# A change to a kernel

A Trainium2 kernel in raw Bass. Each change is traced through the code before it is run; then its result is given, and at the end why.

## The inputs

From the reference program:

~~~python
D_MODEL = 1024
BATCH = 1
SEQ = 512
DEPTH = 2
GRID_W = 64
CTX_LEN = 256
N_EVEN = (DEPTH + 1) // 2
N_ODD = DEPTH // 2
EPS = 1e-6
ML_HEADS = 4
ML_DK = 64
ML_DV = 128
ML_CHUNK = 64
SC_WIDTH = D_MODEL // 2
CONV_K = 3
HYB_SIZES = (ML_HEADS * ML_DK, ML_HEADS * ML_DK, ML_HEADS * ML_DV, ML_HEADS * ML_DV, 4 * ML_HEADS, SC_WIDTH, SC_WIDTH, SC_WIDTH)
HYB_IN = sum(HYB_SIZES)
HYB_OUT = ML_HEADS * ML_DV + SC_WIDTH
ATT_HEADS = 16
KV_HEADS = 4
HEAD_DIM = 64
ATT_IN = (ATT_HEADS + 2 * KV_HEADS) * HEAD_DIM
Q_BLOCK = 128
ROPE_THETA = 10000.0
MLP_HIDDEN = 4 * D_MODEL
MEM_LEN = 256
ROPE_THETA_2 = 500000.0
MLA_HEADS = 8
MLA_NOPE = 64
MLA_ROPE = 32
MLA_V = 64
MLA_Q_LORA = 384
MLA_KV_LORA = 256
DIFF_HEADS = 8
DIFF_D = 64
DIFF_ROT = DIFF_D // 4
MEM_HEADS = 4
MEM_HD = 128
N_BRANCH = 3
D_FF = 4 * D_MODEL
DEEPNORM_ALPHA = (2 * DEPTH) ** 0.25
DEEPNORM_BETA = (8 * DEPTH) ** -0.25
LN_EPS = 1e-5
MLA_OUT = MLA_HEADS * MLA_V
DIFF_QK = DIFF_HEADS * 2 * DIFF_D
def setup_inputs(seed=0):
    out = dict(first_inputs(seed))
    for name, value in second_inputs(seed + 1).items():
        if name != "x":
            out[name + "_2"] = value
    return out
def setup_inputs(seed=0):
    import zlib
    import numpy as np
    out = dict(_drawn_inputs(seed))
    spreads = {}
    factors = {'mlstm_norm_g': 5.931,
     'q_norm_g': 8.0,
     'k_norm_g': 8.0,
     'b_gate_2': 8.0,
     'mla_q_norm_2': 8.0,
     'mla_kv_norm_2': 8.0,
     'mla_w_uq_2': 3.527,
     'diff_lambda_2': 5.394,
     'diff_subln_2': 8.0}
    for name, (base, spread) in spreads.items():
        noise = np.random.default_rng([zlib.crc32(name.encode()), seed]).standard_normal(out[name].shape)
        drawn = base * np.exp(spread * noise) if base else spread * noise
        out[name] = __import__('jax').numpy.asarray(drawn.astype(out[name].dtype))
    for name, factor in factors.items():
        out[name] = (out[name] * factor).astype(out[name].dtype)
    return out
~~~

## The kernel

This version passes the check below. Parts that the changes do not touch are left out, as marked.

~~~python
from contextlib import ExitStack, contextmanager
import concourse.bass as bass
from concourse import mybir
F32, F32R, I32 = mybir.dt.float32, mybir.dt.float32r, mybir.dt.int32
ACT, ALU, AXX = mybir.ActivationFunctionType, mybir.AluOpType, mybir.AxisListType.X
P = 128
D, KT = 1024, 8
CTX, SEQ = 256, 512
TOK = CTX + SEQ
HALF = TOK // 2
X0 = CTX
# ... lines 12 to 19 stand in the diff
PARTS = ((0, CTX, 1), (X0, SEQ, 0))
class Count:
    def __init__(self, credit=0):
        self.base, self.k = credit, 0
# ... lines 24 to 29 stand in the diff
        self.at, self.count, self.uses = 0, Count(), [Count() for _ in range(4)]
    def take(self, pe):
        b = self.at % 4
        self.at += 1
        pe.wait_ge(self.free[b], self.uses[b].next())
        return b
    def look(self, eng):
        b = self.at % 4
        self.at += 1
        eng.wait_ge(self.done, self.count.next())
        return b
    def skip(self, n=1):
        self.at += n
        self.count.next(n)
@contextmanager
def repeat(eng, trips, tiles, n_tiles, counts=(), chain=None):
    shape = ((1, n_tiles),) if isinstance(n_tiles, int) else n_tiles
    if tiles.free is None:
        pairs = [(tiles.count, sum(t * n for t, n in shape))]
    else:
        pairs = [(tiles.uses[b], sum(t * ((n - b + 3) // 4) for t, n in shape)) for b in range(4)]
    pairs += list(counts)
    if chain:
        pairs.append((chain[1], chain[2]))
    starts = [(c.base, c.k) for c, _ in pairs]
    tiles.at = 0
    eng.sem_inc(tiles.entered, 1)
    with eng.Fori(0, trips) as i:
        for (c, s), (b, k) in zip(pairs, starts):
            c.base, c.k = b + k + i * s, 0
        yield i
        if chain:
            eng.wait_ge(chain[0], chain[1].base + chain[1].k)
            assert chain[1].k < chain[2], chain[1].k
            eng.sem_inc(chain[0], chain[2] - chain[1].k)
            chain[1].k = chain[2]
        for c, s in pairs:
            assert c.k == s, (c.k, s, [x is c for x, _ in pairs].index(True), len(pairs))
    tiles.at = 0
    for (c, s), (b, k) in zip(pairs, starts):
        c.base, c.k = b, k + trips * s
def build(nc, a, out, n_blocks, extra):
    with ExitStack() as ctx:
        def sb(name, shape, dt=F32):
            return ctx.enter_context(nc.sbuf_tensor(name, shape, dt))
        def sem(name):
            return ctx.enter_context(nc.semaphore(name))
        psum = ctx.enter_context(nc.psum_tensor("psum", [P, 8, 512], F32))
        X = sb("X", [P, KT, TOK])
        Hh, Hl = sb("Hh", [P, KT, TOK], F32R), sb("Hl", [P, KT, TOK], F32R)
        Gh, Gl = sb("Gh", [P, KT, TOK], F32R), sb("Gl", [P, KT, TOK], F32R)
        raw = sb("raw", [P, 2, WORDS])
        Wh, Wl = sb("Wh", [P, 2, WORDS], F32R), sb("Wl", [P, 2, WORDS], F32R)
        M = sb("M", [P, 4096])
        hand = sb("hand", [P, 2, 512])
        Ph, Pl = sb("Ph", [P, 2, 512], F32R), sb("Pl", [P, 2, 512], F32R)
        Qh, Ql = sb("Qh", [P, 512], F32R), sb("Ql", [P, 512], F32R)
        Kh, Kl = sb("Kh", [P, TOK], F32R), sb("Kl", [P, TOK], F32R)
        Vh, Vl = sb("Vh", [P, 6, P], F32R), sb("Vl", [P, 6, P], F32R)
        diag = sb("diag", [P, 4, P], F32R)
        S0, S1 = sb("S0", [P, 512]), sb("S1", [P, 512])
# ... lines 91 to 102 stand in the diff
        arow = M[:, 3328:4096]
        w_landed = [sem("w_landed0"), sem("w_landed1")]
        w_high, w_low = sem("w_high"), sem("w_low")
        tile_done = sem("tile_done")
        bank_free = [sem(f"bank_free{b}") for b in range(4)]
        acc_done, acc_free = sem("acc_done"), sem("acc_free")
        handed, hand_free = sem("handed"), sem("hand_free")
        v_chain, a_chain = sem("v_chain"), sem("a_chain")
        for_pe, for_act = sem("for_pe"), sem("for_act")
# ... lines 112 to 149 stand in the diff
        @block.gpsimd
        def _(pool):
            pool.sem_inc(w_low, 2)
            with pool.Fori(0, n_blocks // 2) as i:
                for s in range(2):
# ... lines 155 to 161 stand in the diff
                            ("qg", 1), ("kg", 1), ("inv", 2), ("sign", 2))),
                     (LVEC, (("b_gate", 24), ("mla_q", 3), ("mla_kv", 2), ("subln", 1), ("ln1_g", 8), ("ln1_b", 8),
                             ("ln2_g", 8), ("ln2_b", 8), ("lam", 4), ("lam0", 1), ("lam1", 1)))):
    at = 0
    for name, width in items:
# ... lines 167 to 169 left out
NVEC, NLVEC = VEC[None], LVEC[None]
# ... lines 171 to 189 left out
def act_program(nc, block, v, n_blocks, extra):
    X, M, hand, raw, Wh, psum, vec, lvec, sc, tab = (v[n] for n in ("X", "M", "hand", "raw", "Wh", "psum", "vec", "lvec", "sc", "tab"))
    S0, S1, D32 = v["S0"], v["S1"], v["D32"]
    handed, hand_free, a_chain, for_act = v["handed"], v["hand_free"], v["a_chain"], v["for_act"]
    @block.scalar
    def _(act):
        tiles = Tiles(v["tile_done"], v["loops_entered"])
        blocks, landed = [0], [Count(), Count()]
        slots, given, wants, own = [0], Count(), Count(), Count()
        p_slot, pv = [0], Count()
        def next_weights():
            s = blocks[0] % 2
            blocks[0] += 1
            act.wait_ge(v["w_landed"][s], landed[s].next(16))
            act.activation(Wh[:, s], raw[:, s], ACT.Copy).then_inc(v["w_high"], 1)
        def give(src, func, n, p=slice(0, P), pieces=None, **kw):
            s = slots[0] % 2
            slots[0] += 1
            act.wait_ge(hand_free, given.next())
# ... lines 209 to 213 left out
        def from_bank(b, n, func, p=slice(0, P), **kw):
            give(psum[p, b, 0:n], func, n, p, **kw)
        def loop(trips, n_tiles, n_blocks, n_hand, n_wants, n_pv=0):
            assert n_blocks % 2 == 0 and (n_hand + n_pv) % 2 == 0
            counts = [(landed[0], 8 * n_blocks), (landed[1], 8 * n_blocks), (given, n_hand), (wants, n_wants), (pv, n_pv)]
            return repeat(act, trips, tiles, n_tiles, counts)
        def used(n=1):
            for _ in range(n):
# ... lines 222 to 234 stand in the diff
            shift = 0 if which == 0 else 3
            for i, (t0, n, k) in enumerate((t0, n, k) for t0, n in segs for k in range(KT)):
                act.wait_ge(for_act, wants.next())
                for lo, hi, c in parts_of(t0, n):
                    last = act.activation(v["Hh"][:, k, lo:hi], tab[:, i % 2 * SEQ + lo - t0:i % 2 * SEQ + hi - t0],
                                          ACT.Identity, bias=v["mod"][:, 6 * layer + shift, k, c:c + 1])
                last.then_inc(handed, 1)
        def shifted_layer_norm(bcol, to_h):
            for k in range(KT):
                act.wait_ge(for_act, wants.next())
                T, bias = M[:, k * SEQ:(k + 1) * SEQ], v["lvec"][:, bcol + k:bcol + k + 1]
                if to_h:
                    act.activation(v["Hh"][:, k, X0:TOK], T, ACT.Identity, bias=bias)
                act.activation(X[:, k, X0:TOK], T, ACT.Identity, bias=bias).then_inc(handed, 1)
# ... lines 249 to 258 left out
        def attend(nk, keys_per, scale, ahead=None):
# ... lines 260 to 262 left out
            for kt in range(nk):
                b = tiles.look(act)
                act.wait_ge(v["acc_done"], pv.next())
# ... lines 266 to 269 left out
                act.activation(hand[:, s], psum[:, b, :], ACT.Exp, scale=scale).then_inc(handed, 1)
# ... lines 271 to 274 left out
            last.then_inc(handed, 1)
        def last_weights():
            if extra:
                act.wait_ge(v["w_low"], n_blocks - extra + 1)
                next_weights()
# ... lines 280 to 289 stand in the diff
            act.wait_ge(for_act, wants.next())
            act.activation(tab[0:4, 0:TOK], tab[0:4, 0:TOK], ACT.Exp, scale=-1.0).then_inc(a_chain, 1)
            act.wait_ge(a_chain, own.next())
            give(tab[0:4, 0:512], ACT.Ln, 512, slice(0, 4), bias=sc[0:4, 62:63])
            give(tab[0:4, 512:TOK], ACT.Ln, TOK - 512, slice(0, 4), bias=sc[0:4, 62:63])
# ... lines 295 to 303 stand in the diff
                    act.wait_ge(for_act, wants.next())
                    for d in dirs:
                        lo, hi, dg = ml_range(group, kt, d)
                        S, j = (S0, 0) if d == "f" else (S1, 1)
                        bias = dict(bias=v["acol"][:, j, kt, h:h + 1])
# ... lines 309 to 316 left out
                    tiles.skip(1)
                    pv.next(len(dirs))
                act.wait_ge(for_act, wants.next())
                for j in range(2):
                    give(psum[:, 6 + j, 0:n], ACT.Abs, n)
# ... lines 322 to 333 stand in the diff
        shifted_rms(ALL_SEGS, 0, 1)
        mlp(ALL_SEGS)
        norm(ALL_SEGS)
        shifted_rms(ALL_SEGS, 1, 0)
        act.wait_ge(for_act, wants.next())
        act.dma_start(M[:, 0:1024], v["a"]["axial"]).then_inc(v["layer_loaded"], 16)
# ... lines 340 to 358 left out
        act.wait_ge(for_act, wants.next())
        act.dma_start(M[:, 0:512].bitcast(I32), v["a"]["pos"]).then_inc(v["layer_loaded"], 16)
        for j in range(2):
            for t in (2 * j + 1, 2 * j):
                act.wait_ge(for_act, wants.next())
                act.activation(tab[:, t * 512:(t + 1) * 512], S0[:], ACT.Sin).then_inc(v["sines"], 1)
        act.wait_ge(for_act, wants.next())
# ... lines 366 to 374 left out
def second_act(act, v, tiles, used, give, from_bank, loop, norm, mlp, attend, sums, shifted_layer_norm, wants):
    lvec, sc, psum = v["lvec"], v["sc"], v["psum"]
# ... lines 377 to 386 left out
    for _ in range(6):
# ... lines 388 to 390 left out
        from_bank(tiles.look(act), SEQ, ACT.Sqrt, scale=1.0 / n, bias=sc[:, 60:61])
    with loop(4, 24, 2, 0, 0, 8):
        for _ in range(2):
# ... lines 394 to 399 left out
        from_bank(tiles.look(act), SEQ, ACT.Sqrt, scale=1.0 / 128, bias=sc[:, 61:62])
    def diff_head(first=False, last=False):
        def ahead(c):
# ... lines 403 to 406 left out
            if c == 0 and not first:
                act.wait_ge(v["for_act"], wants.next())
# ... lines 409 to 417 left out
        for _ in range(2):
# ... lines 419 to 423 left out
        for _ in range(2):
# ... lines 425 to 431 left out
    norm(X_SEGS, mean=True)
    shifted_layer_norm(LVEC["ln1_b"], True)
    mlp(X_SEGS)
    norm(X_SEGS, mean=True)
    shifted_layer_norm(LVEC["ln2_b"], False)
def pe_program(nc, block, v, n_blocks):
    Hh, Hl, Gh, Gl, Wh, Wl = (v[n] for n in ("Hh", "Hl", "Gh", "Gl", "Wh", "Wl"))
    Ph, Pl, Qh, Ql, Kh, Kl, Vh, Vl = (v[n] for n in ("Ph", "Pl", "Qh", "Ql", "Kh", "Kl", "Vh", "Vl"))
    psum, S0, S1, M, tab, diag, onesr = (v[n] for n in ("psum", "S0", "S1", "M", "tab", "diag", "onesr"))
    ones, bones, ident, rot0, rot1, rot2 = (v[n] for n in ("ones", "bones", "ident", "rot0", "rot1", "rot2"))
    @block.tensor
    def _(pe):
        tiles = Tiles(v["tile_done"], v["loops_entered"], v["bank_free"])
        n_block, low, ready, acc = [0], Count(2), Count(), Count()
        p_slot = [0]
        def weights(width=P):
            s = n_block[0] % 2
            n_block[0] += 1
            pe.wait_ge(v["w_low"], low.next())
            return tuple(w[:, s].rearrange("p (k m) -> p k m", m=width) for w in (Wh, Wl))
        def loop(trips, n_tiles, n_blocks, n_ready, n_acc=0):
            return repeat(pe, trips, tiles, n_tiles, [(low, n_blocks), (ready, n_ready), (acc, n_acc)])
        def wait_ready(n=1):
            pe.wait_ge(v["for_pe"], ready.next(n))
# ... lines 456 to 459 left out
        def project(w, cols, act, t0, n, per_k=None, ks=range(KT), m=P):
            b = tiles.take(pe)
            for k in ks:
                if per_k:
                    wait_ready(per_k)
                mm = mm3(psum[0:m, b, 0:n], (w[0][:, k, cols], w[1][:, k, cols]),
                         (act[0][:, k, t0:t0 + n], act[1][:, k, t0:t0 + n]), k == ks[0], k == ks[-1])
            mm.then_inc(v["tile_done"], 1)
        def project_tokens(w, cols, act_tile, token_tiles, ks=range(KT)):
            b = tiles.take(pe)
            n = cols.stop - cols.start
            for i, tt in enumerate(token_tiles):
                for k in ks:
                    mm = mm3(psum[:, b, i * n:(i + 1) * n], (act_tile(0, k, tt), act_tile(1, k, tt)),
                             (w[0][:, k, cols], w[1][:, k, cols]), k == ks[0], k == ks[-1])
            mm.then_inc(v["tile_done"], 1)
        def exact(dst_rows, n, lhsT, rhs):
            b = tiles.take(pe)
            pe.matmul(psum[0:dst_rows, b, 0:n], lhsT, rhs, start=True, stop=True).then_inc(v["tile_done"], 1)
        H, G = (Hh, Hl), (Gh, Gl)
        def stats(segs, mean=False):
# ... lines 481 to 497 left out
        def attend(rows, nk, keys_per, accs, wait_acc=True, ahead=None):
            width = nk * P // keys_per
            for qb in range(4):
                for c in range(keys_per):
                    b = tiles.take(pe)
                    pe.matmul(psum[:, b, 0:width], Qh[rows, qb * P:(qb + 1) * P], Kh[rows, c * width:(c + 1) * width],
                              start=True, stop=True).then_inc(v["tile_done"], 1)
# ... lines 505 to 507 left out
            def scores(kt):
# ... lines 509 to 511 left out
                pe.matmul(psum[:, b, :], onesr[:], diag[:].rearrange("p b q -> p (b q)"), start=False,
                          stop=True).then_inc(v["tile_done"], 1)
            for kt in range(min(2, nk)):
                scores(kt)
            for kt in range(nk):
# ... lines 517 to 519 left out
                if kt == 0 and wait_acc:
                    pe.wait_ge(v["acc_free"], acc.next())
# ... lines 522 to 525 left out
                mm = mm3(psum[:, accs[0], :], val, (Ph[:, s], Pl[:, s]), first, last)
                if len(accs) == 2:
                    pe.matmul(psum[:, accs[1], :], onesr[:], Ph[:, s], start=first, stop=False)
                    mm = pe.matmul(psum[:, accs[1], :], onesr[:], Pl[:, s], start=False, stop=last)
                mm.then_inc(v["acc_done"], 1)
        def h_tokens(part, k, tt):
# ... lines 532 to 553 stand in the diff
            project(w, slice(0, P), H, t0, n, per_k=1)
        for d in range(2):
            wait_ready()
            b = tiles.take(pe)
            for tt in range(6):
# ... lines 559 to 571 stand in the diff
                for d in range(2):
                    exact(P, n, v["selh"][0:4, :], M[0:4, d * TOK + g0:d * TOK + g0 + n])
                pend = []
                started = set()
                steps = ML_KEYS[group]
                total = sum(len(dirs) for _, dirs in steps)
                pe.wait_ge(v["acc_free"], acc.next())
                def values(kt, d, count):
# ... lines 580 to 583 left out
                    lo, hi, _ = ml_range(group, kt, d)
# ... lines 585 to 590 left out
                for kt, dirs in steps + ((None, ""),):
                    if kt is not None:
                        b = tiles.take(pe)
                        keys = slice(kt * P, (kt + 1) * P)
                        mm3(psum[:, b, 0:n], (Kh[0:64, keys], Kl[0:64, keys]), (q7[0][:, g0:g0 + n], q7[1][:, g0:g0 + n]),
                            True, True).then_inc(v["tile_done"], 1)
# ... lines 597 to 600 left out
                for d in range(2):
                    exact(P, n, v["selh"][0:4, :], M[0:4, (2 + d) * TOK + g0:(2 + d) * TOK + g0 + n])
            wait_ready()
            for j in range(2):
                exact(P, HALF, ones, tab[:, 1280 + j * HALF:1280 + (j + 1) * HALF])
            for _ in range(4):
# ... lines 607 to 612 stand in the diff
            for t0, n in ALL_SEGS:
                project(w, slice(0, P), G, t0, n)
        stats(ALL_SEGS)
        wait_ready(2 * KT)
        mlp(ALL_SEGS)
# ... lines 618 to 650 left out
        with loop(2, SECOND_TILES, 162, SECOND_READY, 4 + 8 + 4):
# ... lines 652 to 665 left out
            with loop(4, 24, 2, 2 * 7, 1):
                for e in range(2):
# ... lines 668 to 672 left out
                    for k in range(3):
                        mm = mm3(psum[0:96, b, :], (uq[0][:, k], uq[1][:, k]), cq[k], k == 0, k == 2)
                    mm.then_inc(v["tile_done"], 1)
                    b = tiles.take(pe)
                    out = psum[:, b, :].rearrange("p (a t) -> p a t", a=2)
                    for k in range(2):
                        mm = mm3(out, (ukv[0][:, k], ukv[1][:, k]), ckv[k], k == 0, k == 1)
                    mm.then_inc(v["tile_done"], 1)
# ... lines 681 to 736 left out
        for _ in range(2 if paired else 1):
# ... lines 738 to 746 left out
def dve_program(nc, block, v, a, out):
    X, M, tab, hand, psum, S0, S1 = (v[n] for n in ("X", "M", "tab", "hand", "psum", "S0", "S1"))
    Hh, Hl, Gh, Gl, Kh, Kl, Qh, Ql, Vh, Vl, Ph, Pl = (v[n] for n in ("Hh", "Hl", "Gh", "Gl", "Kh", "Kl", "Qh", "Ql", "Vh", "Vl", "Ph", "Pl"))
    vec, lvec, mod, sc, ident, ones, diag, acol = (v[n] for n in ("vec", "lvec", "mod", "sc", "ident", "ones", "diag", "acol"))
    D32, selh, masks, arow = v["D32"], v["selh"], v["masks"], v["arow"]
    chain_sem = v["v_chain"]
    @block.vector
    def _(dve):
        tiles = Tiles(v["tile_done"], v["loops_entered"])
        chain, took, pv = Count(), Count(), Count()
        slot, p_slot = [0], [0]
        A = sc[:, 0:16]
        def do(ins):
            ins.then_inc(chain_sem, 1)
            dve.wait_ge(chain_sem, chain.next())
        def tt(dst, x, y, op):
            do(dve.tensor_tensor(dst, x, y, op))
        def ts(dst, x, s0, op0, s1=None, op1=None):
            do(dve.tensor_scalar(dst, x, s0, s1, op0, op1) if op1 else dve.tensor_scalar(dst, x, s0, None, op0))
        def stt(dst, x, s, y, op0, op1):
            do(dve.scalar_tensor_tensor(out=dst, in0=x, scalar=s, in1=y, op0=op0, op1=op1))
        def cp(dst, x):
            do(dve.tensor_copy(dst, x))
# ... lines 770 to 775 left out
        def take(n, p=slice(0, P)):
            dve.wait_ge(v["handed"], took.next())
            s = slot[0] % 2
            slot[0] += 1
            return hand[p, s, 0:n]
        def give_back():
            dve.sem_inc(v["hand_free"], 1)
        def look():
            b = tiles.look(dve)
            return b
        def free(b):
            dve.sem_inc(v["bank_free"][b], 1)
        def for_pe():
            dve.sem_inc(v["for_pe"], 1)
        def for_act():
            dve.sem_inc(v["for_act"], 1)
        def loop(trips, n_tiles, n_hand, n_pv=0, links=512):
            return repeat(dve, trips, tiles, n_tiles, [(took, n_hand), (pv, n_pv)], (chain_sem, chain, links))
        def rstd_of(dst, n, p=slice(0, P)):
            do(dve.reciprocal(dst, take(n, p)))
            give_back()
        def bank_rstd(dst, n):
# ... lines 798 to 810 stand in the diff
                    sq = take(n)
                    if k == 0:
                        cp(S[:, 0:n], sq)
                    else:
# ... lines 815 to 820 stand in the diff
                for k in range(KT + 1):
                    if k < KT:
                        for lo, hi, c in parts_of(t0, n):
                            stt(T[k % 2][:, lo - t0:hi - t0], X[:, k, lo:hi], A[:, 8 * c + k:8 * c + k + 1],
                                (S0, S1)[j][:, lo - t0:hi - t0], ALU.mult, ALU.mult)
                        for_act()
                    if k > 0:
                        dve.wait_ge(v["handed"], took.next())
                        for lo, hi, c in parts_of(t0, n):
                            stt(Hl[:, k - 1, lo:hi], T[(k - 1) % 2][:, lo - t0:hi - t0], mod[:, 6 * layer + shift, k - 1, c:c + 1],
                                Hh[:, k - 1, lo:hi].bitcast(F32), ALU.add, ALU.subtract)
                        for_pe()
        def layer_norm(gcol, bcol, to_h):
# ... lines 834 to 854 left out
            T = lambda k: M[:, k * SEQ:(k + 1) * SEQ]
            for k in range(KT + 1):
# ... lines 857 to 859 left out
                if k > 0:
                    dve.wait_ge(v["handed"], took.next())
# ... lines 862 to 888 left out
        def probabilities(n=SEQ, lo=0, hi=SEQ, times=None):
            dve.wait_ge(v["acc_done"], pv.next())
# ... lines 891 to 900 left out
        def attend(nk, keys_per, ahead=None):
            width = nk * P // keys_per
            open_bank = None
            for i in range(4 * keys_per):
                b = look()
                dve.tensor_reduce(sc[:, 20 + i:21 + i], psum[:, b, 0:width], AXX, ALU.max).then_inc(chain_sem, 1)
# ... lines 907 to 918 left out
            dve.scalar_tensor_tensor(out=diag[:], in0=ident.unsqueeze(1).broadcast_to([P, 4, P]), scalar=-1.0,
                                     in1=maxima.unsqueeze(2).broadcast_to([P, 4, P]), op0=ALU.mult,
                                     op1=ALU.mult).then_inc(v["for_pe"], 1)
            if ahead:
                ahead()
            for kt in range(nk):
# ... lines 925 to 930 left out
                dve.tensor_tensor(Pl[:, s], e, Ph[:, s].bitcast(F32), ALU.subtract).then_inc(v["for_pe"], 1)
        def reciprocal_sums():
            dve.wait_ge(v["handed"], took.next())
            do(dve.reciprocal(S0[:], S0[:]))
        def heads_of_64(tile):
# ... lines 936 to 938 left out
            dve.sem_inc(v["acc_free"], 1)
# ... lines 940 to 947 left out
        dve.wait_ge(v["loaded"], 64)
        dve.sem_inc(v["acc_done"], 2)
        dve.sem_inc(v["acc_free"], 1)
        for b in range(4):
            free(b)
# ... lines 953 to 978 stand in the diff
            for j in range(2):
                c = slice(j * HALF, (j + 1) * HALF)
                ts(f[:, c], psum[64 * d + 32:64 * d + 36, gb[j], 0:HALF], vec[0:4, VEC["gate_b"] + 2 * d + 1:VEC["gate_b"] + 2 * d + 2], ALU.add)
                ts(arow[0:4, c], psum[64 * d:64 * d + 4, gb[j], 0:HALF], vec[0:4, VEC["gate_b"] + 2 * d:VEC["gate_b"] + 2 * d + 1], ALU.add)
            stt(t0, f, -1.0, f, ALU.mult, ALU.max)
# ... lines 984 to 988 left out
            R = M[0:4, d * TOK:(d + 1) * TOK]
# ... lines 990 to 1004 left out
            for_act()
            b = look()
            cp(acol[:, d], psum[:, b, 0:24].rearrange("p (t h) -> p t h", h=4))
            free(b)
            dve.wait_ge(v["rows_done"], d + 1)
# ... lines 1010 to 1015 stand in the diff
                b = look()
                c = slice(t0_, t0_ + n)
                ts(S0[0:64, 0:n], psum[0:64, b, 0:n], 0.125, ALU.mult)
                split(Gh[0:64, 7, c], Gl[0:64, 7, c], S0[0:64, 0:n])
# ... lines 1020 to 1027 stand in the diff
                    b = look()
                    cp(S[:, 0:n], psum[:, b, 0:n])
                    free(b)
                for kt, dirs in ML_KEYS[group]:
                    for d in dirs:
                        j = "fb".index(d)
# ... lines 1034 to 1038 left out
                    for d in dirs:
                        lo, hi, _ = ml_range(group, kt, d)
# ... lines 1041 to 1045 left out
                T = tab[:, 0:n]
                for j in range(2):
# ... lines 1048 to 1056 left out
                    else:
                        tt(T, psum[:, 5, 0:n], T, ALU.mult)
                        tt(H32, H32, T, ALU.add)
                dve.sem_inc(v["acc_free"], 1)
            tt(sq, h32, h32, ALU.mult)
# ... lines 1062 to 1068 stand in the diff
                tt(hj, hj, take(HALF), ALU.mult)
                give_back()
                free(ob[j])
            split(Gh[:, h, :], Gl[:, h, :], h32)
            cu, y = tab[:, 0:TOK + 4], tab[:, TOK + 4:2 * TOK + 4]
            for j in range(2):
# ... lines 1075 to 1080 stand in the diff
                b = look()
                for lo, hi, c in parts_of(t0_, n):
# ... lines 1083 to 1088 stand in the diff
                yy = y[:, p0:p0 + pn]
                ts(yy, cu[:, off - 1:off - 1 + pn], w[0], ALU.mult)
                stt(yy, cu[:, off:off + pn], w[1], yy, ALU.mult, ALU.add)
                stt(yy, cu[:, off + 1:off + 1 + pn], w[2], yy, ALU.mult, ALU.add)
            for t0_, n in ALL_SEGS:
                b = look()
                yy = y[:, t0_:t0_ + n]
# ... lines 1096 to 1101 stand in the diff
        mlp(ALL_SEGS, 5)
        rms(ALL_SEGS, 1, 0)
        for_act()
        dve.wait_ge(v["layer_loaded"], 16)
        cosA, sinA = M[:, 0:SEQ], M[:, SEQ:2 * SEQ]
# ... lines 1107 to 1181 left out
        dve.sem_inc(v["layer_used"], 1)
        with loop(2, SECOND_TILES, 192 + 4 + 8 + 2 * KT, 8 * 4 + 16 * 4 + 4 * 2, links=8192) as l:
# ... lines 1184 to 1219 left out
            T, R = M[:, 5 * SEQ:6 * SEQ], (M[:, 6 * SEQ:7 * SEQ], M[:, 7 * SEQ:8 * SEQ])
# ... lines 1221 to 1279 left out
            def diff_head(before=None, last=False):
# ... lines 1281 to 1299 left out
                for r in (0, 64):
                    rows = slice(r, r + 64)
                    tt(S1[rows, :], psum[rows, 4, :], S0[0:64, :], ALU.mult)
                for r in (0, 64):
                    rows = slice(r, r + 64)
                    tt(hand[rows, slot[0] % 2, :], psum[rows, 6, :], S0[64:128, :], ALU.mult)
                dve.sem_inc(v["acc_free"], 1)
# ... lines 1307 to 1319 left out
            with loop(2, 18, 4, 4) as i:
                for e in range(2):
# ... lines 1322 to 1333 left out
                    dve.sem_inc(v["acc_free"], 1)
# ... lines 1335 to 1347 left out
            dve.sem_inc(v["layer_used"], 1)
# ... lines 1349 to 1352 left out
def weight_blocks(w):
    import numpy as np
    def block(m, cols, rows=slice(None), width=P):
# ... lines 1356 to 1358 left out
        return block(np.concatenate(cols, axis=1), 0)
# ... lines 1360 to 1393 left out
    for l in range(2):
# ... lines 1395 to 1418 left out
        for m in range(KT):
            yield block(w["w_out_2"][l], m * P)
        yield from mlp(w["mlp_w1_2"][l], w["mlp_w2_2"][l])
def shape_constants():
    import math
# ... lines 1424 to 1429 stand in the diff
    const[f, 3, f ^ 16] = 1.0
    rope = np.arange(16)
    const[64 + rope, 4, 80 + rope] = const[80 + rope, 4, 64 + rope] = 1.0
    for c in (0, 64):
        e = np.arange(8)
        const[c + e, 5, c + 8 + e] = const[c + 8 + e, 5, c + e] = 1.0
    masks = np.zeros((P, 2, P), np.float32)
# ... lines 1437 to 1443 left out
    axial = np.concatenate([np.cos(angle), np.sin(angle) * sign], axis=1).astype(np.float32)
    def factors(rot):
        return np.float32(500000.0) ** (-np.arange(0, rot, 2, dtype=np.float32) / np.float32(rot))
    inv2, sign2 = np.zeros((P, 2), np.float32), np.ones((P, 2), np.float32)
    inv2[64:80, 0] = inv2[80:96, 0] = factors(32)
    sign2[64:80, 0] = -1.0
    for c in (0, 64):
# ... lines 1451 to 1457 stand in the diff
    from concourse.bass_utils import run_bass_kernel_spmd
    w = {n: np.asarray(x) for n, x in inputs.items()}
    const, masks, axial, inv2, sign2, lam0 = shape_constants()
    f32 = np.float32
    vec = np.zeros((P, NVEC), f32)
# ... lines 1463 to 1481 left out
    ada = w["ada_w"].reshape(2, KT, P, 6 * KT, P).transpose(0, 3, 2, 1, 4).reshape(ADA_BLOCKS, P, WORDS)
    blocks = list(weight_blocks(w))
    extra = len(blocks) % 2
    blocks += [blocks[-1]] * (2 + extra)
    arrays = {
        "wstream": np.stack(blocks), "ada": np.ascontiguousarray(ada), "const": const, "masks": masks, "axial": axial,
        "vec": vec, "lvec": lvec,
        "xT": np.ascontiguousarray(w["x"][0].T), "ctxT": np.ascontiguousarray(w["ctx"][0].T),
# ... lines 1490 to 1496 stand in the diff
    r = run_bass_kernel_spmd(nc, [{"in_" + n: x for n, x in arrays.items()}], core_ids=[0])
    return np.ascontiguousarray(r.results[0]["out"].T)[None]
~~~

## The check

Each version is built for the chip and then run in the instruction-level simulator with its race detector on. The run must end, and the outputs must be finite and agree with the reference within bounds. A version can fail by a data race, a semaphore race, a deadlock, NaN or inf, wrong values, a read of memory that it has not written, or a refusal by the build. The simulator fills memory that was never written with NaN and refuses most reads of bytes that still belong to an earlier tile.

## Change 1, to the kernel above

~~~diff
--- before.py
+++ after.py
@@ -12,8 +12,10 @@
 EPS, LN_EPS = 1e-6, 1e-5
 ML_HEADS, ML_DV = 4, 128
 ALPHA = (2 * 2) ** 0.25
-CONST_COLS = 6 * P
+CONST_COLS = 6 * P + 2
 ADA_BLOCKS = 2 * 6 * KT
+ADA_FIRST = 2 * KT
+ADA_SLOTS = 3
 WORDS = 1024
 ALL_SEGS = ((0, HALF), (HALF, HALF))
 X_SEGS = ((X0, SEQ),)
@@ -24,6 +26,9 @@
     def next(self, n=1):
         self.k += n
         return self.base + self.k
+def ada_tiles(point):
+    q = ADA_FIRST // 2 + point
+    return (point > 0 and q - 1 < ADA_BLOCKS // 2) + (q < ADA_BLOCKS // 2)
 class Tiles:
     def __init__(self, done, entered, free=None):
         self.done, self.entered, self.free = done, entered, free
@@ -91,12 +96,16 @@
         tab = sb("tab", [P, 4 * SEQ])
         const = sb("const", [P, CONST_COLS])
         ident, ones, bones, rot0, rot1, rot2 = (const[:, i * P:(i + 1) * P] for i in range(6))
+        groups_to_rows = const[:, 6 * P:6 * P + 2]
         onesr = sb("onesr", [P, P], F32R)
         vec = sb("vec", [P, NVEC])
         lvec = sb("lvec", [P, NLVEC])
         mod = sb("mod", [P, 12, KT, 2])
         sc = sb("sc", [P, 64])
         acol = sb("acol", [P, 2, 6, 4])
+        silu = sb("silu", [P, KT, 32])
+        ada_sum = sb("ada_sum", [P, 2, 2 * P])
+        stage = sb("stage", [P, ADA_SLOTS, WORDS])
         D32 = tab[:, 1280:1536].rearrange("p (d t) -> p d t", d=2)
         selh = tab[:, 1536:1664]
         masks = M[:, 3072:3328].rearrange("p (d t) -> p d t", d=2)
@@ -112,38 +121,46 @@
         loaded, layer_loaded, stored = sem("loaded"), sem("layer_loaded"), sem("stored")
         masks_loaded = sem("masks_loaded")
         ada_landed = [sem(f"ada_landed{s}") for s in range(4)]
+        stage_landed = [sem(f"stage_landed{s}") for s in range(ADA_SLOTS)]
+        ada_used, ada_summed = sem("ada_used"), sem("ada_summed")
         x_final, loops_entered = sem("x_final"), sem("loops_entered")
         layer_used, rows_done, sines = sem("layer_used"), sem("rows_done"), sem("sines")
         block = ctx.enter_context(nc.Block())
+        ada_read = []
         names = dict(locals())
+        pe_program(nc, block, names, n_blocks)
         @block.sync
         def _(sp):
-            def load_ada(slot, n):
-                sp.dma_start(M[:, slot * WORDS:(slot + 1) * WORDS], a["ada"][n, :, :]).then_inc(ada_landed[slot], 16)
             sp.dma_start(const[:], a["const"]).then_inc(loaded, 16)
             sp.dma_start(vec[:], a["vec"]).then_inc(loaded, 16)
-            for s in range(4):
-                load_ada(s, s)
             for dst, src in ((X[:, :, 0:CTX], a["ctxT"].rearrange("(k p) t -> p k t", p=P)),
                              (X[:, :, X0:TOK], a["xT"].rearrange("(k p) t -> p k t", p=P))):
                 sp.dma_start(dst, src).then_inc(loaded, 16)
+            for n in range(ADA_FIRST):
+                if n >= 4:
+                    sp.wait_ge(*ada_read[n - 4])
+                s = n % 4
+                sp.dma_start(M[:, s * WORDS:(s + 1) * WORDS], a["ada"][n, :, :]).then_inc(ada_landed[s], 16)
             for s in range(2):
                 sp.dma_start(raw[:, s], a["wstream"][s, :, :]).then_inc(w_landed[s], 16)
-            def next_four(i, four):
-                for s in range(4):
-                    m = 4 * four + s
-                    sp.wait_ge(tile_done, 16 * i + max(1, 2 * m))
-                    load_ada(s, 8 * i + m + 4)
-            with sp.Fori(0, ADA_BLOCKS // 8 - 1) as i:
-                for four in range(2):
-                    next_four(i, four)
-            next_four(ADA_BLOCKS // 8 - 1, 0)
-            sp.wait_ge(tile_done, 2 * ADA_BLOCKS)
+            sp.wait_ge(*ada_read[ADA_FIRST - 1])
             sp.dma_start(M[:, 3072:3328], a["masks"]).then_inc(masks_loaded, 16)
-            with sp.Fori(1, n_blocks // 2) as i:
+            def load_weights(i, s):
+                sp.wait_ge(w_low, 2 * i + s + 1)
+                sp.dma_start(raw[:, s], a["wstream"][2 * i + s, :, :]).then_inc(w_landed[s], 16)
+            staged = ADA_FIRST
+            for n in range(2, 28):
+                while staged < ADA_BLOCKS and staged - ADA_FIRST - ADA_SLOTS < 4 * (n - 2):
+                    if staged >= ADA_FIRST + ADA_SLOTS:
+                        sp.wait_ge(*ada_read[staged - ADA_SLOTS])
+                    s = staged % ADA_SLOTS
+                    sp.dma_start(stage[:, s], a["ada"][staged, :, :]).then_inc(stage_landed[s], 16)
+                    staged += 1
+                load_weights(n // 2, n % 2)
+            assert staged == ADA_BLOCKS
+            with sp.Fori(14, n_blocks // 2) as i:
                 for s in range(2):
-                    sp.wait_ge(w_low, 2 * i + s + 1)
-                    sp.dma_start(raw[:, s], a["wstream"][2 * i + s, :, :]).then_inc(w_landed[s], 16)
+                    load_weights(i, s)
             sp.wait_ge(x_final, 1)
             sp.dma_start(out.rearrange("(k p) t -> p k t", p=P), X[:, :, X0:TOK]).then_inc(stored, 16)
             sp.wait_ge(stored, 16)
@@ -155,7 +172,6 @@
                     pool.wait_ge(w_high, 2 * i + s + 1)
                     pool.tensor_tensor(Wl[:, s], raw[:, s], Wh[:, s].bitcast(F32), ALU.subtract).then_inc(w_low, 1)
         act_program(nc, block, names, n_blocks, extra)
-        pe_program(nc, block, names, n_blocks)
         dve_program(nc, block, names, a, out)
 VEC, LVEC = {}, {}
 for table, items in ((VEC, (("cc", 16), ("ada_b", 96), ("n1g", 16), ("n2g", 16), ("gate_b", 4), ("mg", 4), ("conv_w", 12),
@@ -222,13 +238,23 @@
                 b = tiles.look(act)
             next_weights()
             return b
-        def norm(segs, mean=False):
-            if mean:
-                from_bank(tiles.look(act), segs[0][1], ACT.Copy, scale=1.0 / D)
-            act.wait_ge(for_act, wants.next())
+        def used_beside_ada(n, point):
+            for _ in range(n):
+                b = tiles.look(act)
+                tiles.skip(ada_tiles(point))
+                point += 1
+            next_weights()
+            return point
+        def squares(segs):
             for t0, n in segs:
                 for k in range(KT):
                     give(X[:, k, t0:t0 + n], ACT.Square, n)
+        def norm(segs, mean=False, squared=False):
+            if mean:
+                from_bank(tiles.look(act), segs[0][1], ACT.Copy, scale=1.0 / D)
+            if not squared:
+                act.wait_ge(for_act, wants.next())
+                squares(segs)
             for t0, n in segs:
                 from_bank(tiles.look(act), n, ACT.Sqrt, scale=1.0 / D, bias=sc[:, 60 + mean:61 + mean])
         def shifted_rms(segs, layer, which):
@@ -280,10 +306,11 @@
         act.wait_ge(v["loaded"], 64)
         act.sem_inc(hand_free, 2)
         give(vec[:, 0:16], ACT.Sigmoid, 16)
+        squares(ALL_SEGS)
+        tiles.skip(ADA_FIRST)
         next_weights()
         next_weights()
-        tiles.skip(2 * ADA_BLOCKS)
-        norm(ALL_SEGS)
+        norm(ALL_SEGS, squared=True)
         shifted_rms(ALL_SEGS, 0, 0)
         used(2)
         for d in range(2):
@@ -295,9 +322,10 @@
             act.wait_ge(for_act, wants.next())
             act.activation(M[0:4, (2 + d) * TOK:(3 + d) * TOK], tab[0:4, 0:TOK], ACT.Exp, scale=-1.0).then_inc(v["rows_done"], 1)
             tiles.skip(1)
+        point = 0
         for h in range(ML_HEADS):
-            used(2)
-            used(2)
+            point = used_beside_ada(2, point)
+            point = used_beside_ada(2, point)
             for group, n in ((0, CTX), (1, SEQ)):
                 tiles.skip(2)
                 for kt, dirs in ML_KEYS[group]:
@@ -322,12 +350,16 @@
                 tiles.skip(2)
             for _ in range(2):
                 from_bank(tiles.look(act), HALF, ACT.Sqrt, scale=1.0 / ML_DV, bias=sc[:, 60:61])
-            b0, b1 = tiles.look(act), tiles.look(act)
+            b0 = tiles.look(act)
+            tiles.skip(ada_tiles(point))
+            b1 = tiles.look(act)
+            tiles.skip(ada_tiles(point + 1))
+            point += 2
             next_weights()
             from_bank(b0, HALF, ACT.Sigmoid)
             from_bank(b1, HALF, ACT.Sigmoid)
             for _ in range(3):
-                used(2)
+                point = used_beside_ada(2, point)
         for m in range(KT):
             used(2)
         norm(ALL_SEGS)
@@ -532,22 +564,48 @@
             return H[part][:, k, tt * P:(tt + 1) * P]
         pe.wait_ge(v["loaded"], 64)
         wait_ready()
-        silu = v["sc"][:, 0:16].rearrange("p (k c) -> p k c", c=2)
-        landed = [Count() for _ in range(4)]
-        with repeat(pe, ADA_BLOCKS // 8, tiles, 16, [(c, 32) for c in landed] + [(ready, 8)]):
-            for m in range(9):
-                if m < 8:
-                    pe.wait_ge(v["ada_landed"][m % 4], landed[m % 4].next(16))
-                    w = M[:, m % 4 * WORDS:(m % 4 + 1) * WORDS].rearrange("p (k m) -> p k m", m=P)
-                    b = tiles.take(pe)
-                    for k in range(KT):
-                        mm = pe.matmul(psum[0:2, b, 0:P], silu[:, k, :], w[:, k, :], start=k == 0, stop=k == KT - 1)
+        silu, ada_sum = v["silu"], v["ada_sum"]
+        ada_landed, stage_landed = [Count() for _ in range(4)], [Count() for _ in range(ADA_SLOTS)]
+        used_blocks, summed = Count(), Count()
+        def ada_products(q):
+            b = tiles.take(pe)
+            for j in range(2):
+                n = 2 * q + j
+                if n < ADA_FIRST:
+                    s = n % 4
+                    pe.wait_ge(v["ada_landed"][s], ada_landed[s].next(16))
+                    w = M[:, s * WORDS:(s + 1) * WORDS]
+                else:
+                    s = n % ADA_SLOTS
+                    pe.wait_ge(v["stage_landed"][s], stage_landed[s].next(16))
+                    w = v["stage"][:, s]
+                w = w.rearrange("p (k m) -> p k m", m=P)
+                for k in range(KT):
+                    rows = slice(32 * (k % 4), 32 * (k % 4) + 32)
+                    mm = pe.matmul(psum[rows, b, j * P:(j + 1) * P], silu[:, k, :], w[:, k, :], start=k < 4, stop=k >= 4)
+                if j == 0:
+                    mm.then_inc(v["ada_used"], 1)
+                    v["ada_read"].append((v["ada_used"], used_blocks.next()))
+                else:
                     mm.then_inc(v["tile_done"], 1)
-                if m > 0:
-                    b = tiles.take(pe)
-                    wait_ready()
-                    rows = S0[0:2, (m - 1) % 2 * P:((m - 1) % 2 + 1) * P]
-                    pe.matmul(psum[:, b, 0:2], rows, ident[0:2, 0:2], start=True, stop=True).then_inc(v["tile_done"], 1)
+                    v["ada_read"].append((v["tile_done"], tiles.at))
+        def ada_columns(q):
+            b = tiles.take(pe)
+            pe.wait_ge(v["ada_summed"], summed.next())
+            for j in range(2):
+                mm = pe.matmul(psum[:, b, 2 * j:2 * j + 2], ada_sum[:, q % 2, j * P:(j + 1) * P], v["groups_to_rows"],
+                               start=True, stop=True)
+            mm.then_inc(v["tile_done"], 1)
+        def ada(point):
+            if point > 0 and ADA_FIRST // 2 + point - 1 < ADA_BLOCKS // 2:
+                ada_columns(ADA_FIRST // 2 + point - 1)
+            if ADA_FIRST // 2 + point < ADA_BLOCKS // 2:
+                ada_products(ADA_FIRST // 2 + point)
+        for q in range(ADA_FIRST // 2):
+            ada_products(q)
+            if q > 0:
+                ada_columns(q - 1)
+        ada_columns(ADA_FIRST // 2 - 1)
         stats(ALL_SEGS)
         w = weights()
         for t0, n in ALL_SEGS:
@@ -559,13 +617,18 @@
                 mm = pe.matmul(psum[:, b, 4 * tt:4 * tt + 4], v["arow"][0:4, tt * P:(tt + 1) * P], ident[0:4, 0:4], start=True, stop=True)
             mm.then_inc(v["tile_done"], 1)
         pe.wait_ge(v["rows_done"], 2)
+        point = 0
         for h in range(ML_HEADS):
             w = weights()
             for t0, n in ALL_SEGS:
                 project(w, slice(0, P), H, t0, n)
+                ada(point)
+                point += 1
             w = weights()
-            project_tokens(w, slice(0, P), h_tokens, range(0, 4))
-            project_tokens(w, slice(0, P), h_tokens, range(4, 6))
+            for token_tiles in (range(0, 4), range(4, 6)):
+                project_tokens(w, slice(0, P), h_tokens, token_tiles)
+                ada(point)
+                point += 1
             wait_ready()
             q7 = (Gh[0:64, 7], Gl[0:64, 7])
             for group, g0, n in ((0, 0, CTX), (1, X0, SEQ)):
@@ -607,6 +670,8 @@
                 w = weights()
                 for t0, n in ALL_SEGS:
                     project(w, slice(0, P), H, t0, n)
+                    ada(point)
+                    point += 1
         wait_ready()
         for m in range(KT):
             w = weights()
@@ -798,13 +863,7 @@
             b = look()
             rstd_of(dst, n)
             free(b)
-        def rms(segs, layer, which):
-            shift, scale = (0, 1) if which == 0 else (3, 4)
-            T = (tab[:, 0:SEQ], tab[:, SEQ:2 * SEQ])
-            g0 = VEC[("n1g", "n2g")[which]] + 8 * layer
-            for c in range(2):
-                stt(A[:, 8 * c:8 * c + 8], mod[:, 6 * layer + scale, :, c], 1.0, vec[:, g0:g0 + 8], ALU.add, ALU.mult)
-            for_act()
+        def sum_squares(segs):
             for j, (t0, n) in enumerate(segs):
                 S = (S0, S1)[j]
                 for k in range(KT):
@@ -815,6 +874,15 @@
                         tt(S[:, 0:n], S[:, 0:n], sq, ALU.add)
                     give_back()
                 for_pe()
+        def rms(segs, layer, which, summed=False):
+            shift, scale = (0, 1) if which == 0 else (3, 4)
+            T = (tab[:, 0:SEQ], tab[:, SEQ:2 * SEQ])
+            g0 = VEC[("n1g", "n2g")[which]] + 8 * layer
+            for c in range(2):
+                stt(A[:, 8 * c:8 * c + 8], mod[:, 6 * layer + scale, :, c], 1.0, vec[:, g0:g0 + 8], ALU.add, ALU.mult)
+            if not summed:
+                for_act()
+                sum_squares(segs)
             for j, (t0, n) in enumerate(segs):
                 bank_rstd((S0, S1)[j][:, 0:n], n)
             for j, (t0, n) in enumerate(segs):
@@ -953,26 +1021,38 @@
         cp(v["onesr"][:], ones)
         for i, c in enumerate((EPS, LN_EPS, 1.0)):
             do(dve.memset(sc[:, 60 + i:61 + i], c))
+        do(dve.memset(v["silu"][:], 0.0))
         sg = take(16)
-        tt(sc[:, 0:16], vec[:, 0:16], sg, ALU.mult)
+        tt(v["silu"][:, :, 0:2], vec[:, 0:16].rearrange("p (k c) -> p k c", c=2), sg.rearrange("p (k c) -> p k c", c=2), ALU.mult)
         give_back()
         for_pe()
-        with loop(ADA_BLOCKS // 8, 16, 0, links=32) as i:
-            for m in range(9):
-                if m < 8:
-                    b = look()
-                    cp(S0[0:2, m % 2 * P:(m % 2 + 1) * P], psum[0:2, b, 0:P])
-                    free(b)
-                    for_pe()
-                if m > 0:
-                    b = look()
-                    at = VEC["ada_b"] + m - 1
-                    ts(mod[:, i, m - 1, :], psum[:, b, 0:2], vec[:, bass.ds(i * 8 + at, 1)], ALU.add)
-                    free(b)
+        sum_squares(ALL_SEGS)
+        def sum_ada(q):
+            b = look()
+            cp(v["ada_sum"][:, q % 2, :], psum[:, b, 0:2 * P])
+            free(b)
+            dve.sem_inc(v["ada_summed"], 1)
+        def keep_ada(q):
+            b = look()
+            i, m = q // 4, 2 * (q % 4)
+            at = VEC["ada_b"] + 8 * i + m
+            tt(mod[:, i, m:m + 2, :], psum[:, b, 0:4].rearrange("p (m c) -> p m c", c=2),
+               vec[:, at:at + 2].unsqueeze(2).broadcast_to([P, 2, 2]), ALU.add)
+            free(b)
+        def ada(point):
+            if point > 0 and ADA_FIRST // 2 + point - 1 < ADA_BLOCKS // 2:
+                keep_ada(ADA_FIRST // 2 + point - 1)
+            if ADA_FIRST // 2 + point < ADA_BLOCKS // 2:
+                sum_ada(ADA_FIRST // 2 + point)
+        for q in range(ADA_FIRST // 2):
+            sum_ada(q)
+            if q > 0:
+                keep_ada(q - 1)
+        keep_ada(ADA_FIRST // 2 - 1)
         def finish():
             dve.sem_inc(v["x_final"], 1)
         dve.wait_ge(v["masks_loaded"], 16)
-        rms(ALL_SEGS, 0, 0)
+        rms(ALL_SEGS, 0, 0, summed=True)
         t0, f = tab[0:4, 0:TOK], tab[0:4, TOK:2 * TOK]
         gb = [look(), look()]
         for d in range(2):
@@ -1010,6 +1090,7 @@
         for b in gb:
             free(b)
         h32, sq = tab[:, 512:1280], tab[:, 1280:2048]
+        point = 0
         for h in range(ML_HEADS):
             ts(selh[0:4, :], ones[0:4, :], ident[0:4, h:h + 1], ALU.mult)
             for j, (t0_, n) in enumerate(ALL_SEGS):
@@ -1020,8 +1101,13 @@
                 cp(S0[0:64, 0:n], psum[64:128, b, 0:n])
                 split(Kh[0:64, c], Kl[0:64, c], S0[0:64, 0:n])
                 free(b)
+                ada(point)
+                point += 1
             values(look(), 0, 4, P)
+            ada(point)
             values(look(), 4, 2, P)
+            ada(point + 1)
+            point += 2
             for_pe()
             for group, g0, n in ((0, 0, CTX), (1, X0, SEQ)):
                 for S in (S0, S1):
@@ -1062,7 +1148,11 @@
             for_pe()
             for j in range(2):
                 bank_rstd((S0, S1)[j][:, 0:HALF], HALF)
-            ob = [look(), look()]
+            ob = []
+            for j in range(2):
+                ob.append(look())
+                ada(point)
+                point += 1
             for j in range(2):
                 hj = h32[:, j * HALF:(j + 1) * HALF]
                 stt(hj, hj, vec[:, VEC["mg"] + h:VEC["mg"] + h + 1], (S0, S1)[j][:, 0:HALF], ALU.mult, ALU.mult)
@@ -1075,6 +1165,8 @@
                 b = look()
                 cp((S0, S1)[j][:, 0:HALF], psum[:, b, 0:HALF])
                 free(b)
+                ada(point)
+                point += 1
             for c in (0, CTX + 1, CTX + 2, TOK + 3):
                 do(dve.memset(cu[:, c:c + 1], 0.0))
             for j, (t0_, n) in enumerate(ALL_SEGS):
@@ -1083,6 +1175,8 @@
                     off = 1 if c == 1 else 3
                     tt(cu[:, lo + off:hi + off], psum[:, b, lo - t0_:hi - t0_], (S0, S1)[j][:, lo - t0_:hi - t0_], ALU.mult)
                 free(b)
+                ada(point)
+                point += 1
             for p0, pn, c in PARTS:
                 off = p0 + (1 if c == 1 else 3)
                 w = [vec[:, VEC["conv_w"] + 4 * i + h:VEC["conv_w"] + 4 * i + h + 1] for i in range(3)]
@@ -1096,6 +1190,8 @@
                 tt(yy, psum[:, b, 0:n], yy, ALU.mult)
                 free(b)
                 split(Gh[:, 4 + h, t0_:t0_ + n], Gl[:, 4 + h, t0_:t0_ + n], yy)
+                ada(point)
+                point += 1
         for_pe()
         add_gated(ALL_SEGS, 2)
         rms(ALL_SEGS, 0, 1)
@@ -1424,6 +1520,9 @@
     import numpy as np
     f = np.arange(P)
     const = np.zeros((P, 6, P), np.float32)
+    to_rows = np.zeros((P, 2), np.float32)
+    for c in range(2):
+        to_rows[c::32, c] = 1.0
     const[:, 0] = np.eye(P)
     const[:, 1] = 1.0
     const[:, 2] = f[:, None] // 64 == f[None, :] // 64
@@ -1451,7 +1550,7 @@
         inv2[c:c + 8, 1] = inv2[c + 8:c + 16, 1] = factors(16)
         sign2[c:c + 8, 1] = -1.0
     lam0 = [0.8 - 0.6 * math.exp(-0.3 * l) for l in range(2)]
-    return const.reshape(P, -1), masks.reshape(P, -1), axial, inv2, sign2, lam0
+    return np.concatenate([const.reshape(P, -1), to_rows], axis=1), masks.reshape(P, -1), axial, inv2, sign2, lam0
 def kernel(**inputs):
     import numpy as np
     import concourse.bacc as bacc
@@ -1490,7 +1589,7 @@
         "memT": np.ascontiguousarray(w["mem_2"][0].T),
         "pos": np.ascontiguousarray(np.broadcast_to(w["positions_2"].astype(np.int32), (P, SEQ))),
     }
-    nc = bacc.Bacc("TRN2", target_bir_lowering=False, num_devices=1)
+    nc = bacc.Bacc("TRN2", target_bir_lowering=False, num_devices=1, dynamic_dma_scratch_size=1024)
     a = {n: nc.dram_tensor("in_" + n, x.shape, mybir.dt.from_np(x.dtype), kind="ExternalInput").ap() for n, x in arrays.items()}
     out = nc.dram_tensor("out", (D, SEQ), F32, kind="ExternalOutput").ap()
     build(nc, a, out, len(blocks), extra)
~~~

### Trace

1. Hunks in order.
- Constants: CONST_COLS 770, ADA_FIRST 16, ADA_SLOTS 3, `ada_tiles(point)`.
- SBUF: `groups_to_rows`, `silu` [P,8,32], `ada_sum` [P,2,256], `stage` [P,3,1024]. New semaphores: `stage_landed`, `ada_used`, `ada_summed`.
- `pe_program` is built first and fills `ada_read`. Sync loads 16 ada blocks into M and 80 into `stage`, paced among the weight loads.
- ACT: squares taken early, 16 tiles skipped, `used_beside_ada`, skips around b0 and b1.
- PE: products in four 32-row groups, `ada_columns`, and `ada(point)` after the projections of each head.
- DVE: `sum_squares` early, `sum_ada`/`keep_ada`, and `ada(point)` after looks, including between the two `ob` looks.
- Host: `to_rows`. DMA scratch is set to 1024.

2. Does SBUF still fit? X and the four H/G buffers take 122880 B. raw and W add 24576 (147456), M 16384 (163840), hand 4096 (167936), Ph/Pl 8192 (176128), Q 4096 (180224), K 6144 (186368), V 6144 (192512), diag 2048 (194560), S0/S1 4096 (198656), tab 8192 (206848), const 3080 (209928), onesr 512 (210440). vec (170 columns) adds 680, lvec (68 columns) 272, mod 768, sc 256 and acol 192: 212608. The new silu 1024, ada_sum 2048 and stage 12288 give 227968. The Trainium skill's SBUF page puts the active size at 224 KiB = 229376 B, less the DMA scratch. With 1024 B of scratch, about 228,200 remain, so about 200 B are spare. Rounding const, vec and lvec up to 32 B costs 64 more. It fits, and no GpSimd DMA is printed that would need the scratch.

3. Are the product matmuls legal and right? lhsT is `silu[:, k, :]`, 128x32, and the output rows start at 0, 32, 64 or 96. `start=k < 4` opens each quadrant once and k=4..7 accumulates. With j=1, start clears the bits of that bank and quadrant again, but the j=0 columns are already complete and only bits are cleared, not data. All 128 rows of 256 columns are written, since silu is memset to zero before columns 0:2 are filled. `to_rows[c::32, c]` then sums rows c, 32+c, 64+c and 96+c. The values come out right.

4. Do the first-phase tile counts agree? PE makes 8 products and 8 columns, 16 tiles. DVE looks in the same order: sum 0, sum 1, keep 0, and so on. ACT has `tiles.skip(ADA_FIRST)` = 16. Buffer `ada_sum[:, q % 2]`: sum_ada(2) comes after keep_ada(0), which looked at the tile of columns(0), so the old read is finished. The rule holds in the later phase too, where keep q-1 precedes sum q.

5. Early reads. `rms(ALL_SEGS, 0, 0)` needs mod groups 0 and 1, blocks 0..15, all kept by then. M slot 3 (3072:4096) is overwritten by masks only after `sp.wait_ge(*ada_read[ADA_FIRST - 1])`, which is tile_done at the last product's index. Sum squares uses S0/S1, and the old ada use of S0 is gone. The 16 square gives are paired with 16 takes after the sigmoid.

6. Does stage pacing block? At n=2, blocks 16..18 load. At n=3, blocks 19..22 load and need reads of 16..19, which are points 0 and 1; those run under weight block 1, already loaded. At n=4, blocks 23..26 need reads up to 23, points 2 and 3, under weight block 2, loaded at n=2. At n=5, blocks 27..30 need reads up to 27, point 5, under weight block 3, loaded at n=3. Sync alone makes no cycle.

7. Points per head. PE: 2 + 2 + 4*2 = 12. ACT: 4 + 2 + 6 = 12. DVE: 2 + 2 + 2 (ob) + 2 + 2 + 2 = 12. `ada_tiles` gives 1 at point 0, 2 at 1..39 and 1 at point 40 (q=48). This agrees with PE.

8. Are there enough banks while DVE holds one? At points 0..3 each projection bank is freed before `ada` in the printed Q/K loop; the free inside `values` is left out. The three later projection loops (the S0/S1 copy, the conv input, yy) free before `ada` too. The `ob` pair differs:
`ob.append(look())`, `ada(point)`, twice, and only afterwards `free(ob[j])` in the next loop.

9. Run head 0, points 4 and 5. Call the PE tiles T0.. and let T0's bank be x.
- T0: project, first half, bank x.
- ada(4), q=12: columns(11) is T1, bank x+1; products(12) is T2, bank x+2.
- T3: project, second half, bank x+3.
- ada(5), q=13: columns(12) is T4, bank x again (`b = self.at % 4`).
T4 begins with `pe.wait_ge(self.free[b], self.uses[b].next())`. The count includes the free that belongs to T0.

10. Who gives that free? DVE looks at T0 (ob[0]) and runs ada(4): keep_ada(11) looks at T1 and frees x+1, sum_ada(12) looks at T2 and frees x+2. It looks at T3 (ob[1]) and then runs ada(5): keep_ada(12) does `b = look()`, waiting for tile_done to reach T4. `free(ob[0])` stands behind that wait in the same instruction stream. PE waits for that very free before it takes T4.

11. Could ACT release it? ACT looks at b0, skips 2, looks at b1 (T3 is done), skips 2, and `from_bank` only hands a Sigmoid to `hand`; it signals `handed`. `bank_free` is incremented in the printed code only by DVE's `free`. The initial `free(b)` covers just each bank's first use. So no credit is spare, and the old pair `ob = [look(), look()]` had no tile between or behind it that DVE had to look at before the frees.

12. The cycle does not depend on timing: columns(12) exists in every build, since 12 < 48. It is met in head 0, after the first attention part.

13. Forecast: space, operands and early reads close, and no earlier fault shows in the printed lines. PE waits on bank x's free while DVE waits on T4's tile_done, so the run is expected to stop in a deadlock in the first head.

Verdict before the run: it deadlocks (chance of passing: 3 in 100).

### Result

The version deadlocked.

~~~text
DeadlockException: Deadlock detected!
simulate(): machine quiescent with 11 timeline(s) still parked — deadlock:
  Core 0: PE waits for DVE, DVE waits for PE.
  The program has branches, so an instruction said to be still to come may never run.
  Core 0: PE is stuck at I-845 (EventSemaphore, just before kernel.py:596): bank_free0 (Sem105) is 14 and must be >= 15. DVE I-14509 (EventSemaphore, just before kernel.py:834) would add 1, but comes 1 instruction after I-14507, where DVE is stuck; 137 more instructions would add to it.
  Core 0: DVE is stuck at I-14507 (TensorTensor, kernel.py:828): tile_done (Sem104) is 56 and must be >= 57. PE I-847 (Matmult, kernel.py:596) would add 1, but comes 2 instructions after I-845, where PE is stuck; 530 more instructions would add to it.
  Core 0: PL is stuck at I-10851 (TensorTensor, kernel.py:173): w_high (Sem102) is 5 and must be >= 6. ACT I-11040 (Activation, kernel.py:220) would add 1, but ACT is stuck at it; 164 more instructions would add 
~~~

## Trying a fix

Steps 9 and 10 found this fault. `bank_free0` at 14 of 15 is T4's take of T0's bank. DVE at `tile_done` 56 of 57 is `keep_ada(12)` waiting for T4. `free(ob[0])` must come before it, after ACT's Sigmoid, which therefore has to precede `next_weights()`.

~~~diff
--- before.py
+++ after.py
@@ -351,12 +351,9 @@
             for _ in range(2):
                 from_bank(tiles.look(act), HALF, ACT.Sqrt, scale=1.0 / ML_DV, bias=sc[:, 60:61])
-            b0 = tiles.look(act)
-            tiles.skip(ada_tiles(point))
-            b1 = tiles.look(act)
-            tiles.skip(ada_tiles(point + 1))
-            point += 2
+            for _ in range(2):
+                from_bank(tiles.look(act), HALF, ACT.Sigmoid)
+                tiles.skip(ada_tiles(point))
+                point += 1
             next_weights()
-            from_bank(b0, HALF, ACT.Sigmoid)
-            from_bank(b1, HALF, ACT.Sigmoid)
             for _ in range(3):
                 point = used_beside_ada(2, point)
@@ -1149,15 +1146,13 @@
             for j in range(2):
                 bank_rstd((S0, S1)[j][:, 0:HALF], HALF)
-            ob = []
             for j in range(2):
-                ob.append(look())
-                ada(point)
-                point += 1
-            for j in range(2):
+                b = look()
                 hj = h32[:, j * HALF:(j + 1) * HALF]
                 stt(hj, hj, vec[:, VEC["mg"] + h:VEC["mg"] + h + 1], (S0, S1)[j][:, 0:HALF], ALU.mult, ALU.mult)
                 tt(hj, hj, take(HALF), ALU.mult)
                 give_back()
-                free(ob[j])
+                free(b)
+                ada(point)
+                point += 1
             split(Gh[:, h, :], Gl[:, h, :], h32)
             cu, y = tab[:, 0:TOK + 4], tab[:, TOK + 4:2 * TOK + 4]
~~~

DVE now frees each gate bank before its `ada`, so T4 gets its bank. ACT hands both Sigmoids before `next_weights()`: weight block 5 lands only after stage block 27 is read at point 5, so the old order would close a second cycle. Tile order, twelve points per head and the paired gives and takes stay equal. What remains is a fault further on that the stop hid, such as one in left-out lines, but no printed count points to one. Chance of passing: 86 in 100.

The patched version passed the check.

The run confirms that both hunks together end the deadlock; neither was tested alone, so the need for the ACT hunk rests on the code. The patched version was not run on a chip. The patch cures the fault. Every `ada` point keeps its place in the tile order. It gives up ACT's chance to convert the next weights before the two Sigmoids. The later printed projection loops already free before `ada(point)`, so none needs mending.

## Why change 1 failed

A ring slot is only reusable if its free stands, in the consumer's own stream, before any wait for a tile that takes that slot again or for anything that the producer does after that take. The rule comes from `Tiles.take`, with four banks in turn. Before the change the two `ob` looks held two banks with no tile between them. The free that the message names, I-14509, comes 1 instruction after the stuck TensorTensor: it is the `free(b)` of `keep_ada(12)`, T4's own, and only the next increment in DVE's stream. The free that T4's take is owed is `free(ob[0])`, further on.

A second rule joins it. A hand-off that leads to a free must not stand behind a wait for progress that the producer can make only after that free. Before the change, each load in sync's loop of weight loads waited for `w_low` alone, so ACT could run `next_weights()` ahead of the Sigmoids. The change put waits on `ada_read` in front of those loads. With DVE's order mended alone, `take(HALF)` would wait for a Sigmoid behind that wait, and the products it needs stand behind the bank that DVE still holds (not run).

These semaphore waits would hang a chip as well.

The trace in hindsight. Steps 8 to 10 decided it. One false point: step 11 has ACT get past b1 so that `from_bank` "only hands a Sigmoid to `hand`; it signals `handed`". ACT never gets there: `next_weights()` comes first and stalls, as the message shows at I-11040. Step 6 had the needed fact, reads up to 27 at n=5, but did not join it to ACT; the first hunk of the patched version does. The totals of steps 2 and 7 recount correctly (227968 B, 12 points), and the build's success settles the space doubt. The unseen body of `values` does not bear on the finding.

To carry over. When new tiles are interleaved between existing looks over a ring of four PSUM banks, check that each held bank is freed before its consumer waits for a tile that needs it again, or for a later one. Check also that every helper engine's hand-off on which such a free depends comes before any wait that depends on the producer getting past its next take of that bank.
